# A change to a kernel

A Trainium2 kernel in raw Bass. Each change is traced through the code before it is run; then its result is given, and at the end why.

## The inputs

From the reference program:

~~~python
D_MODEL = 1024
BATCH = 1
SEQ = 1024
DEPTH = 1
N_META = 16
EPS = 1e-6
POOL_WINDOWS = (2, 4, 8, 16)
N_POOL_GROUPS = 4
D_POOL = D_MODEL // 2
POOL_GROUP = D_POOL // N_POOL_GROUPS
N_HEADS = 8
D_LAT = D_MODEL // 8
N_IDX_HEADS = 8
D_IDX = 32
INDEX_SCALE = (N_IDX_HEADS ** -0.5) * (D_IDX ** -0.5)
ATTN_SCALE = D_LAT ** -0.5
Q_BLOCK = 128
TOP_K_MAX = 256
D_CONV = D_MODEL // 2
CONV_WIDTH = 3
N_BRANCH = 3
D_FF = -(-8 * D_MODEL // (3 * 256)) * 256
SPLITS = (D_POOL, N_HEADS * D_LAT, D_LAT, N_IDX_HEADS * D_IDX, D_IDX,
          N_IDX_HEADS, D_CONV, D_CONV, D_CONV, N_BRANCH * D_MODEL)
N_IN = sum(SPLITS)
MEM_LEN = 256
HEAD_DIM = 64
CHUNK = 128
A_GROUPS = 4
A_WIDTH = D_MODEL // 2
A_GROUP_W = A_WIDTH // A_GROUPS
SWA_HEADS = 4
SWA_KV_HEADS = 2
SWA_WIDTH = SWA_HEADS * HEAD_DIM
SWA_KV_WIDTH = SWA_KV_HEADS * HEAD_DIM
WINDOW = 128
MEM_HEADS = 4
MEM_WIDTH = MEM_HEADS * HEAD_DIM
MIX_WIDTH = A_WIDTH + SWA_WIDTH + MEM_WIDTH
N_BUCKETS = 32
NEG = -1e30
def setup_inputs(seed=0):
    out = dict(first_inputs(seed))
    for name, value in second_inputs(seed + 1).items():
        if name != "x":
            out[name + "_2"] = value
    return out
def setup_inputs(seed=0):
    import zlib
    import numpy as np
    out = dict(_drawn_inputs(seed))
    spreads = {}
    factors = {'b_gate': 8.0,
     'kv_norm_g': 3.459,
     'mem_norm_g_2': 8.0,
     'v_norm_g_2': 17.576,
     'v_norm_b_2': 41.808,
     'attn_sinks_2': 129.772,
     'b_spatial_2': 5.51,
     'rel_bias_2': 28.044}
    for name, (base, spread) in spreads.items():
        noise = np.random.default_rng([zlib.crc32(name.encode()), seed]).standard_normal(out[name].shape)
        drawn = base * np.exp(spread * noise) if base else spread * noise
        out[name] = __import__('jax').numpy.asarray(drawn.astype(out[name].dtype))
    for name, factor in factors.items():
        out[name] = (out[name] * factor).astype(out[name].dtype)
    return out
~~~

## The kernel

This version passes the check below. Parts that the changes do not touch are left out, as marked.

~~~python
from contextlib import ExitStack
import numpy as np
import concourse.bass as bass
from concourse import mybir
ALU = mybir.AluOpType
ACT = mybir.ActivationFunctionType
F32 = mybir.dt.float32
F32R = mybir.dt.float32r
P = 128
D = 1024
KD = D // P
S = 1024
META = 16
T = S + META
# ... lines 15 to 20 left out
FC = D_FF // P
BANK = 512
NB = S // P
MEM = 256
DH = 64
# ... lines 26 to 31 left out
HALF = [(0, BANK), (BANK, BANK)]
# ... lines 33 to 47 left out
        tiles.extend((key, j) for j in range(n_tiles))
# ... lines 49 to 84 left out
        ticks.extend((key, j) for j in range(n))
# ... lines 86 to 120 left out
def build(nc, I, out, scratch):
# ... lines 122 to 129 left out
    AT2 = {key: PB2 + n for n, key in enumerate(PANELS2)}
    TICK2 = {key: L2 + n for n, key in enumerate(TICKS2)}
# ... lines 132 to 145 left out
        kind, m = key
        if kind == "wout":
            return I["w_out_2"][0][P * m:P * m + P, :]
        if kind in ("mk", "mv"):
# ... lines 150 to 155 left out
        kind, m = key
        cols = {"c": C0, "kw": KI0, "qi": QI0 + P * m, "u": U0 + P * m, "q": Q0 + P * m, "cb": CB0 + P * m,
                "cc": CC0 + P * m, "cu": CU0 + P * m, "g0": G0 + P * m, "g1": G0 + D + P * m, "g2": G0 + 2 * D + P * m}
        if kind in cols:
# ... lines 160 to 165 left out
    with ExitStack() as ctx:
# ... lines 167 to 174 left out
        x_hi = place("x_hi", [P, KD, T], F32R)
        x_lo = place("x_lo", [P, KD, T], F32R)
        W_RAW = at[0]
        w_raw = place("w_raw", [P, 2, KD * P], F32)
        w_hi = place("w_hi", [P, 2, KD * P], F32R)
        w_lo = place("w_lo", [P, 2, KD * P], F32R)
# ... lines 181 to 212 left out
        mx2 = place("mx2", [P, 2, 4], F32)
# ... lines 214 to 218 left out
        ST = at[0]
# ... lines 220 to 278 left out
        def xb(low, prod, k):
# ... lines 280 to 282 left out
            return (x_lo if low else x_hi)[:, m + k, t0:t0 + BANK]
# ... lines 284 to 298 left out
        def sr(low, s):
            k = s % SLOTS
            if s >= 5 * HJ - 1:
                return (x_lo if low else x_hi)[:, k, BANK:S]
            return x_hi[:, k, 0:BANK] if not low else x_lo[:, k, 0:BANK] if k < 4 else x_hi[:, k + 2, 0:BANK]
# ... lines 304 to 309 left out
        RS = 1152 + 2 * KD * T * 4 + 6 * KD * P * 4
# ... lines 311 to 344 left out
        bias = place("bias", [P, 4, 2 * P], F32, ST + 8 * S)
# ... lines 346 to 351 left out
        p_s = place("p_s", [P, 2, 4, 2 * P], F32, ST + 12 * S)
        p2_hi = place("p2_hi", [P, 2, BANK], F32R, ST + 20 * S)
        p2_lo = place("p2_lo", [P, 2, BANK], F32R, ST + 24 * S)
        z_s = place("z_s", [P, BANK], F32, RS + 32 * S)
# ... lines 356 to 359 left out
        ps = ctx.enter_context(nc.psum_tensor("ps", [P, 8, BANK], F32))
# ... lines 361 to 364 left out
        whi_done, wlo_done, lin_full, pair_full = sem("whi_done"), sem("wlo_done"), sem("lin_full"), sem("pair_full")
# ... lines 366 to 376 left out
        gate_done, y_done, gated, gate_used = sem("gate_done"), sem("y_done"), sem("gated"), sem("gate_used")
# ... lines 378 to 395 left out
        zt_done, b_done = sem("zt_done"), sem("b_done")
        mx_step, pn_step, pt_full = sem("mx_step"), sem("pn_step"), sem("pt_full")
# ... lines 398 to 405 left out
        SCORES = [(b, k0 + ch * w, w, hg) for b in range(NB) for k0, nch, w in pieces(b) for ch in range(nch) for hg in range(2)]
# ... lines 407 to 415 left out
        GROUPS = [(b, g) for b in range(NB) for g in range(2)]
# ... lines 417 to 459 left out
        zs_done, ZS_0 = gate_done, 4 * KD
        zcopy_done, ZCOPY_0 = y_done, 4 * KD
        e2_done, E2_0 = exp_done, 4 * len(GROUPS)
# ... lines 463 to 496 left out
        def released2(key, j):
            kind, m = key
            if kind == "z":
                return (zs_done, ZS_0 + 2 * (m - 4) + j + 1) if m >= 4 else (zcopy_done, ZCOPY_0 + 4 * m + j + 1)
# ... lines 501 to 507 left out
        LIN_AT = {key: n for n, key in enumerate(LINEAR2)}
        def lin_bank(key, j):
            kind, m = key
            return {"mk": 1 + m, "mv": 4 + m}.get(kind, LIN_AT[key, j] % 3)
        def up_released(key):
            kind, n = key
            return {"x2": (x2_copied, X2_0 + n + 1), "mem": (memlo_done, MEMLO_0 + 2 * n + 2), "wsp": (wtlo_done, WTLO_0 + 1),
# ... lines 515 to 520 stand in the diff
        def released(key, j):
            kind, m = key
            if kind in ("g0", "g2"):
                return gate_done, 2 * (m + (KD if kind == "g2" else 0)) + j + 1
            if kind in ("wa", "wc"):
                return y_done, 2 * (m + (KD if kind == "wc" else 0)) + j + 1
# ... lines 527 to 603 left out
        MX = 3 * NB
        def out_weights(k):
            if k < 2:
                p = AT2["wout", k]
                return w_hi[:, p % 2, :], w_lo[:, p % 2, :]
# ... lines 609 to 611 left out
        def _(sp):
# ... lines 613 to 617 left out
            def load(p, src):
                if p >= 2:
                    sp.wait_ge(wlo_done, p - 1)
                dst = w_raw[:, p % 2, 0:width(p)]
                sp.dma_start(dst.rearrange("p (k c) -> p k c", c=P) if len(src.shape) == 3 else dst, src).then_inc(raw_load[p % 2], 16)
# ... lines 623 to 708 left out
            def store_inner(j):
# ... lines 710 to 712 left out
                for k, src in enumerate((a[0], a_cmb[1], a_cmb[0], b[0], a_cmb[3], a_cmb[2], b[1])):
                    sp.dma_start(as_scratch[k, j], src[:, :]).then_inc(as_store[j % 2], 16)
            for n in range(FC):
# ... lines 716 to 731 left out
                else:
                    sp.wait_ge(wdt_done, WDT_DONE_0 + 4 * j + 4)
                    for k, src in enumerate((wt1[:, :], wdr[:, 0, :], wdr[:, 1, :], wdr[:, 2, :])):
                        sp.dma_start(wt_scratch[k, j], src).then_inc(wt_store, 16)
# ... lines 736 to 739 left out
            for s in range(STEPS):
# ... lines 741 to 761 left out
                if s in PANEL_STEPS:
                    key = PANELS2[PANEL_STEPS.index(s)]
                    load(AT2[key], second_source(key))
# ... lines 765 to 780 left out
            for key in PANELS2[6:]:
                load(AT2[key], second_source(key))
                if key == ("sq", 0):
                    sp.wait_ge(skf_done, SKF_0 + 4)
                    sp.dma_start(kd_f[DH:P, 0, :], kd_f[0:DH, 0, :]).then_inc(kd_copies, 16)
                    sp.dma_start(kd_f[0:DH, 1, :], kd_f[DH:P, 1, :]).then_inc(kd_copies, 16)
                if key == ("wout", 2):
                    for n in range(4):
                        sp.wait_ge(x2_store[n], 32)
                    sp.wait_ge(lg_full, LG_0 + len(UNITS2))
                    sp.dma_start(x2_tok[:, :, :], x2_scratch.rearrange("(r p) d -> p r d", p=P)).then_inc(x2_load, 16)
                    sp.wait_ge(pt_full, len(TURN_AT))
                    sp.dma_start(pg[:, :], I["post_norm_g_2"][0].partition_broadcast(P)).then_inc(pg_load, 16)
                    sp.wait_ge(pv_full, PV_0 + len(UNITS2))
# ... lines 795 to 802 left out
        def _(pe):
# ... lines 804 to 809 left out
            def product(key, rhs_hi, rhs_lo, chunks, kd=KD, extra=None, ready=None, behind=None):
                p = PANEL_AT[key]
                s = p % 2
                pe.wait_ge(wlo_done, p + 1)
                for j, (t0, n) in enumerate(chunks):
# ... lines 815 to 825 left out
                    mm.then_inc(lin_full, 1)
# ... lines 827 to 861 left out
            def first_tile(kind, j, group, between=None):
                p = PANEL_AT[kind, 0]
                pe.wait_ge(wlo_done, p + 1)
                pe.wait_ge(xlo_done, KD * group + KD)
                b, (t0, n) = open_tile(TILE_AT[(kind, 0), j]), FULL[j]
                for k in range(KD):
# ... lines 868 to 870 left out
                    if k == KD - 1:
                        mm.then_inc(lin_full, 1)
# ... lines 873 to 884 left out
            for j, (t0, w) in enumerate(FULL):
                b = open_tile(TILE_AT[("csum", 0), j])
                pe.wait_ge(csq_done, j + 1)
                pe.matmul(ps[:, b, 0:w], ones[:, :], c_sq[:, t0:t0 + w], start=True, stop=True).then_inc(lin_full, 1)
# ... lines 889 to 892 left out
            mm.then_inc(lin_full, 1)
            def scores(n):
                blk, k0, w, hg = SCORES[n]
# ... lines 896 to 910 left out
            for m in range(4):
                scored_product("u", m, FULL)
                if m == 2:
                    pe.wait_ge(cn_done, 1)
                    for j, (t0, tiles, _) in enumerate(XGROUPS):
# ... lines 916 to 918 left out
                        mm.then_inc(lin_full, 1)
# ... lines 920 to 922 left out
            pe.wait_ge(wlo_done, p + 1)
            for g in range(4):
                pe.wait_ge(pooled_done, g + 1)
                for j, (t0, w) in enumerate(HALF):
# ... lines 927 to 929 left out
                    mm.then_inc(lin_full, 1)
# ... lines 931 to 958 left out
            def dense(i, parts=(0, 1)):
                key, j = BEHIND[i]
                p, n = PANEL_AT[key], TILE_AT[key, j]
                if 0 in parts:
                    pe.wait_ge(wlo_done, p + 1)
# ... lines 964 to 976 left out
                for k in [k for part in parts for k in range(4 * part, 4 * part + 4)]:
                    for e, (w, r) in enumerate(((w_hi, x_hi), (w_hi, x_lo), (w_lo, x_hi))):
                        mm = pe.matmul(ps[:, tile_bank(key, j), :], w[:, p % 2, P * k:P * k + P], r[:, k, t0:t0 + BANK],
                                       start=k == 0 and e == 0, stop=k == KD - 1 and e == 2)
                if 1 in parts:
                    mm.then_inc(lin_full, 1)
# ... lines 983 to 995 left out
            def weigh(g, r):
# ... lines 997 to 1002 left out
                elif r == 0 and g >= 1:
# ... lines 1004 to 1030 left out
            for m in range(KD):
                product(("wb1", m), x_hi, x_lo, [(BANK, BANK)])
# ... lines 1033 to 1037 left out
            def norm_spread(h):
                pe.wait_ge(diag_done, 4 * h + 4)
                pe.matmul(ps[:, 6 - h, :], ones[:, :], n_diag[:, HALF[h][0]:HALF[h][0] + BANK], start=True, stop=True).then_inc(rs_full, 1)
            for h in range(2):
                for m in range(KD):
                    product(("wo%d" % h, m), x_hi, x_lo, [HALF[h]], ready=KD * h if m == 0 else None)
# ... lines 1044 to 1123 left out
            def final_norm_spread(h, b):
                pe.wait_ge(diag_done, 8 + 4 * h + 4)
                pe.matmul(ps[:, b, :], ones[:, :], n_diag[:, HALF[h][0]:HALF[h][0] + BANK], start=True, stop=True).then_inc(rs_full, 1)
            def linear(key, j, rhs_hi, rhs_lo, t0, n, inside=None):
                p = AT2[key]
                at = LIN_AT[key, j]
                pe.wait_ge(wlo_done, p + 1)
                if at >= 3:
                    pe.wait_ge(*released2(*LINEAR2[at - 3]))
                for k in range(KD):
                    if key == ("au", 0):
                        pe.wait_ge(nlo_odd if k % 2 else nlo_even, 4 * j + k // 2 + 1)
                    for i, (wt, r) in enumerate(((w_hi, rhs_hi), (w_hi, rhs_lo), (w_lo, rhs_hi))):
                        mm = pe.matmul(ps[:, lin_bank(key, j), 0:n], wt[:, p % 2, P * k:P * k + P], r[:, k, t0:t0 + n],
                                       start=k == 0 and i == 0, stop=k == KD - 1 and i == 2)
                    if inside is not None and k == KD // 2:
                        inside()
                mm.then_inc(lin_full, 1)
# ... lines 1142 to 1145 left out
            for s in range(STEPS):
# ... lines 1147 to 1155 left out
                if s in (5 * HJ + 1, 5 * HJ + 3):
                    pe.wait_ge(dn_done, 16)
                    linear(("mk", (s - 5 * HJ) // 2), 0, memt_hi, memt_lo, 0, MEM)
                if s in (6 * HJ + 1, 6 * HJ + 3):
                    pe.wait_ge(dn_done, 24)
                    linear(("mv", (s - 6 * HJ) // 2), 0, memt_hi, memt_lo, 0, MEM)
            def panel2(key):
                for j, (t0, w) in enumerate(HALF):
                    linear(key, j, x_hi, x_lo, t0, w)
# ... lines 1165 to 1171 left out
            def both_panels(j, t0):
                at = [LIN_AT[("au", m), j] for m in range(2)]
                for m in range(2):
                    pe.wait_ge(wlo_done, AT2["au", m] + 1)
                    pe.wait_ge(*released2(*LINEAR2[at[m] - 3]))
                for k in range(KD):
                    pe.wait_ge(nlo_odd if k % 2 else nlo_even, 4 * j + k // 2 + 1)
                    for m in range(2):
                        for i, (wt, r) in enumerate(((w_hi, x_hi), (w_hi, x_lo), (w_lo, x_hi))):
                            mm = pe.matmul(ps[:, at[m] % 3, :], wt[:, AT2["au", m] % 2, P * k:P * k + P], r[:, k, t0:t0 + BANK],
                                           start=k == 0 and i == 0, stop=k == KD - 1 and i == 2)
                        if k == KD - 1:
                            mm.then_inc(lin_full, 1)
# ... lines 1185 to 1187 left out
            linear(("au", 0), 0, x_hi, x_lo, 0, BANK)
# ... lines 1189 to 1204 left out
            linear(("au", 1), 0, x_hi, x_lo, 0, BANK)
# ... lines 1206 to 1226 left out
            for m in range(4):
                linear(("av", m), 0, x_hi, x_lo, 0, BANK, (lambda: turn_values(2 * m - 1)) if m else None)
                linear(("av", m), 1, x_hi, x_lo, BANK, BANK)
                turn_values(2 * m)
            linear(("au", 2), 0, x_hi, x_lo, 0, BANK, lambda: turn_values(7))
# ... lines 1232 to 1235 left out
            linear(("au", 2), 1, x_hi, x_lo, BANK, BANK)
            spatial(0)
            linear(("au", 3), 0, x_hi, x_lo, 0, BANK)
            spatial(1)
            spatial(2)
            linear(("au", 3), 1, x_hi, x_lo, BANK, BANK)
            spatial(3)
            spatial(4)
            linear(("sk", 0), 0, x_hi, x_lo, 0, BANK)
            spatial(5)
            spatial(6)
            linear(("sk", 0), 1, x_hi, x_lo, BANK, BANK)
            spatial(7)
            panel2(("sv", 0))
# ... lines 1250 to 1255 left out
            for kind in ("sq", "mq"):
                for m in range(2):
                    panel2((kind, m))
            for m in range(4, 7):
                panel2(("z", m))
            pe.wait_ge(sqlo_done, SQLO_0 + 4)
            pe.wait_ge(mqlo_done, MQLO_0 + 4)
            pe.wait_ge(kdlo_done, KDLO_0 + 1)
            pe.wait_ge(mklo_done, MKLO_0 + 2)
            pe.wait_ge(svlo_done, SVLO_0 + 4)
            pe.wait_ge(sp_sum, SPSUM_0 + 8)
# ... lines 1267 to 1282 stand in the diff
                pe.wait_ge(pn_done, PN_0 + 4 * n + 4)
                for kc in key_chunks(n):
                    if n >= 1 and (n - 1, kc) in TURN_AT:
                        pe.wait_ge(p2lo_done, P2LO_0 + TURN_AT[n - 1, kc] + 1)
                    for h in range(4):
                        mm = pe.transpose(ps[:, 6 + kc, P * h:P * h + P], p_s[:, n % 2, 2 * (h % 2) + h // 2, P * kc:P * kc + P], ident[:, :])
                    mm.then_inc(pt_full, 1)
            def values2(n):
                blk, kind = UNITS2[n]
                if n >= 1:
                    pe.wait_ge(pvg_done, 2 * n)
                pe.wait_ge(p2lo_done, P2LO_0 + TURN_AT[n, 1] + 1)
                for c in range(2):
                    chunks = key_chunks(n)
                    for kc in chunks:
                        if kind:
                            v_hi, v_lo = mv_hi[:, kc, P * c:P * c + P], mv_lo[:, kc, P * c:P * c + P]
                        else:
                            v_hi, v_lo = vd_hi[:, blk - 1 + kc, c, :], vd_lo[:, blk - 1 + kc, c, :]
                        for i, (a, r) in enumerate(((v_hi, p2_hi), (v_hi, p2_lo), (v_lo, p2_hi))):
# ... lines 1303 to 1317 stand in the diff
                for i, (y, w) in enumerate(((x_hi, hi), (x_lo, hi), (x_hi, lo))):
                    mm = pe.matmul(ps[:, b, :], y[:, k, P * b:P * b + P], w[:, half * BANK:half * BANK + BANK],
                                   start=k == 0 and i == 0, stop=k == KD - 1 and i == 2)
                return mm
            for k in range(KD):
                pe.wait_ge(wlo_done, AT2["wout", k] + 1)
                pe.wait_ge(ylob_done if k % 2 else yloa_done, (YLOB_0 if k % 2 else YLOA_0) + k // 2 + 1)
                for b in ((0, 1, 2, 4, 5, 6, 7, 3) if k == 0 else range(NB)):
                    if k == 0 and b == 3:
                        pe.wait_ge(pvg_done, 2 * len(UNITS2))
                    mm = out_step(0, k, b)
                    if k == KD - 1:
                        mm.then_inc(lin_full, 1)
            for b in range(NB):
# ... lines 1332 to 1334 left out
                mm.then_inc(lin_full, 1)
        @block.scalar
        def _(act):
            def split(p):
# ... lines 1339 to 1341 left out
                if p >= 2:
                    act.wait_ge(lin_full, through(p - 2))
                act.copy(w_hi[:, p % 2, 0:width(p)], w_raw[:, p % 2, 0:width(p)]).then_inc(whi_done, 1)
            def split_behind(key):
                split(PANEL_AT[key] + 2)
            def tile(key, j):
                act.wait_ge(lin_full, TILE_AT[key, j] + 1)
# ... lines 1349 to 1395 left out
            for m in range(2):
                for j, (t0, w) in enumerate(HALF):
# ... lines 1398 to 1433 left out
            def store(kind, m, func, done, stores, dram, bias):
# ... lines 1435 to 1437 left out
                for j, (t0, w) in enumerate(HALF):
                    rectified(kind, m, j, 0)
                    b = tile((kind, m), j)
                    act.activation(ring[:, m % 2, t0:t0 + w], ps[:, b, :], func, bias=bias).then_inc(done, 1)
# ... lines 1442 to 1453 left out
            for g in range(4):
                for j, (t0, w) in enumerate(HALF):
# ... lines 1456 to 1464 left out
            def branch(g, w, i, base):
                for m in range(KD):
                    if base + m >= 2:
                        act.wait_ge(gate_used, base + m - 1)
                    for j, (t0, n) in enumerate(HALF):
                        b = tile((g, m), j)
                        act.activation(stage[:, m % 2, t0:t0 + n], ps[:, b, :], ACT.Sigmoid,
                                       bias=v("b_gate", KD * i + m)).then_inc(gate_done, 1)
                    split_behind((g, m))
                    for j, (t0, n) in enumerate(HALF):
# ... lines 1475 to 1479 left out
            for m in range(4):
# ... lines 1481 to 1491 left out
                for j, (t0, w) in enumerate(HALF):
# ... lines 1493 to 1505 left out
            def exp(g, h):
                nk = block_keys(GROUPS[g][0])
                act.wait_ge(nm_done, 4 * g + h + 1)
                act.activation(logit[:, g % 2, h, 0:nk], logit[:, g % 2, h, 0:nk], ACT.Exp, bias=neg_max[:, g % 2, h:h + 1],
                               scale=ATTN_SCALE, accum_out=row_sum[:, g % 2, h:h + 1]).then_inc(exp_done, 1)
            def evict(i):
                key, j = BEHIND[i]
                m = key[1]
                if key[0] == "g1":
# ... lines 1515 to 1517 left out
                    act.activation(g1_ring[:, m % 2, half(j)], ps[:, b, :], ACT.Sigmoid, bias=v("b_gate", KD + m)).then_inc(g1_done, 1)
# ... lines 1519 to 1567 left out
            for j, (t0, w) in enumerate(HALF):
                if j:
                    act.wait_ge(lin_full, TILE_AT[("wb1", KD - 1), 0] + 1)
# ... lines 1571 to 1575 left out
            def squares(h, m):
                if m >= 2:
                    act.wait_ge(acca_done, 7 * h + max(m - 2, 1))
                elif h:
# ... lines 1580 to 1671 left out
            def tile2(key, j):
                act.wait_ge(lin_full, TICK2[key, j] + 1)
                return lin_bank(key, j)
# ... lines 1675 to 1678 left out
            def behind2(key):
                split(AT2[key] + 2)
# ... lines 1681 to 1685 left out
            def memory_panel(n):
                kind, m = (("mk", 0), ("mk", 1), ("mv", 0), ("mv", 1))[n]
                b = tile2((kind, m), 0)
# ... lines 1689 to 1696 left out
            def normed_high(q):
                m, (t0, w) = q % KD, HALF[q // KD]
# ... lines 1699 to 1727 left out
            for s in range(STEPS):
# ... lines 1729 to 1766 left out
                if s in SPLIT_STEPS:
                    split(AT2[PANELS2[SPLIT_STEPS.index(s)]])
            def v_tile(m, j):
                t0, w = HALF[j]
                b = tile2(("av", m), j)
# ... lines 1772 to 1779 left out
            def u_tile(m, j):
                t0, w = HALF[j]
                b = tile2(("au", m), j)
                act.activation(yz[:, m, t0:t0 + w], ps[:, b, :], ACT.Gelu_apprx_tanh).then_inc(au_done, 1)
            def u_panel(m):
                for j in range(2):
                    u_tile(m, j)
                behind2(("au", m))
# ... lines 1788 to 1822 left out
            for m in range(2):
                u_tile(m, 1)
                behind2(("au", m))
            residual(12)
            for m in range(4):
# ... lines 1828 to 1831 left out
                behind2(("av", m))
# ... lines 1833 to 1840 left out
            for n in range(2):
                b = up(("flip", n))
                act.copy(bias[:, n:n + 3:2, :], ps[:, b, :].rearrange("p (h k) -> p h k", h=2)).then_inc(bias_done, 1)
            u_tile(2, 1)
            behind2(("au", 2))
# ... lines 1846 to 1849 left out
            for j, (t0, w) in enumerate(HALF):
                b = tile2(("sk", 0), j)
                for c in range(2):
                    act.copy(kd_f[DH * c:DH * c + DH, c, t0:t0 + w], ps[DH * c:DH * c + DH, b, :]).then_inc(skf_done, 1)
            behind2(("sk", 0))
            act.wait_ge(sp_done, SP_0 + 8)
            for j, (t0, w) in enumerate(HALF):
                b = tile2(("sv", 0), j)
                act.copy(sv_f[:, t0:t0 + w], ps[:, b, :]).then_inc(svf_done, 1)
            behind2(("sv", 0))
            for n in range(2):
                b = up(("svt", n))
                for u in range(2):
                    act.copy(vd_hi[:, 4 * n:4 * n + 4, :, DH * u:DH * u + DH],
                             ps[:, b, :].rearrange("p (b c d) -> p b c d", b=4, c=2)).then_inc(svhi_done, 1)
            for kind, hi, done in (("sq", sq_hi, sqhi_done), ("mq", mq_hi, mqhi_done)):
                for m in range(2):
                    for j, (t0, w) in enumerate(HALF):
                        b = tile2((kind, m), j)
                        act.copy(hi[:, m, t0:t0 + w], ps[:, b, :]).then_inc(done, 1)
                    behind2((kind, m))
            act.wait_ge(kd_copies, 32)
            act.copy(kd_hi[:, :, :], kd_f[:, :, :]).then_inc(kdhi_done, 1)
            act.wait_ge(kdlo_done, KDLO_0 + 1)
            act.wait_ge(svlo_done, SVLO_0 + 4)
            def exps2(n):
# ... lines 1876 to 1885 stand in the diff
                    act.activation(se2[:, n % 2, :], se2[:, n % 2, :], ACT.Exp).then_inc(b_done, 1)
            for m in range(4, 8):
# ... lines 1888 to 1893 stand in the diff
            def y_high(m):
                act.wait_ge(zt_done, min(2 * m + 2, NB))
# ... lines 1896 to 1924 stand in the diff
                if k < 4:
                    act.wait_ge(lg_full, LG_0 + len(UNITS2))
                else:
                    act.wait_ge(yloa_done, YLOA_0 + (2 if k < 6 else 4))
                    act.wait_ge(ylob_done, YLOB_0 + (2 if k < 6 else 4))
                act.copy(out_weights(k)[0], w_raw[:, p % 2, :]).then_inc(whi_done, 1)
            for m in range(2, 4):
                y_high(m)
            out_high(2)
            y_high(4)
            y_high(5)
            out_high(3)
            y_high(6)
            y_high(7)
            for k in range(4, KD):
                out_high(k)
            for b in range(NB):
                act.wait_ge(lin_full, TICK2[("wout", KD - 1), b] + 1)
# ... lines 1943 to 1948 left out
            for b in range(NB):
                act.wait_ge(lin_full, TICK2[("wout", KD - 1), NB + b] + 1)
# ... lines 1951 to 1958 left out
        def _(dve):
# ... lines 1960 to 1979 left out
            for t0, tiles, w in XGROUPS:
                for c in range(KD):
                    dve.wait_ge(xhi_done, n + 1)
                    dve.scalar_tensor_tensor(out=x_lo[:, c, t0:t0 + w], in0=ps[:, 4 + n % 4, 0:w], scalar=v("norm1_g", c),
                                             in1=x_hi[:, c, t0:t0 + w], op0=ALU.mult, op1=ALU.subtract).then_inc(xlo_done, 1)
                    n += 1
            for m in range(2):
                for j, (t0, w) in enumerate(HALF):
# ... lines 1988 to 1992 left out
            for j, (t0, w) in enumerate(FULL):
                dve.wait_ge(lin_full, TILE_AT[("csum", 0), j] + 1)
# ... lines 1995 to 2011 left out
            for n, (blk, k0, w, hg) in enumerate(SCORES):
                a = SC_AT[blk] + k0
# ... lines 2014 to 2055 left out
            def mask(g, h):
# ... lines 2057 to 2062 left out
                for pc, (k0, nch, w) in enumerate(pieces(blk)):
                    n = base + h * ncp + pc
                    a = SC_AT[blk] + k0
# ... lines 2066 to 2068 left out
                    dve.tensor_tensor_reduce(wide(logit[:, g % 2, h, k0:k0 + nch * w], nch), pair(n, nch, w),
# ... lines 2070 to 2085 left out
            def gated_half(h, m):
# ... lines 2087 to 2089 left out
                dve.wait_ge(lin_full, TILE_AT[key, 0] + 1)
# ... lines 2091 to 2095 left out
            def attended(c):
                dve.wait_ge(ofhi_done, OFHI_0 + c + 1)
                dve.tensor_tensor(x_lo[:, c, 0:BANK], o_f[:, c, :], x_hi[:, c, 0:BANK], ALU.subtract).then_inc(oflo_odd, 1)
# ... lines 2099 to 2103 left out
            for g, (blk, hg) in enumerate(GROUPS):
# ... lines 2105 to 2117 left out
                if blk >= 4:
                    dve.wait_ge(ohi_done, g + 1)
                    dve.tensor_tensor(x_lo[:, 4 * hg:4 * hg + 4, P * blk:P * blk + P],
# ... lines 2121 to 2126 left out
            def mixed_low(j, m):
                dve.wait_ge(mhi_done, KD * j + m + 1)
                dve.tensor_tensor(x_lo[:, m, half(j)], mh[j][:, m, :], x_hi[:, m, half(j)], ALU.subtract).then_inc(mlo_done, 1)
# ... lines 2130 to 2141 left out
            def combined_weights(n):
# ... lines 2143 to 2147 left out
                elif n == 2:
                    dve.wait_ge(*low_w(10))
                elif n:
# ... lines 2151 to 2196 left out
            for h in range(2):
                for m in range(KD):
# ... lines 2199 to 2201 left out
                    dve.wait_ge(lin_full, TILE_AT[key, 0] + 1)
# ... lines 2203 to 2289 left out
            def normed_low(q):
                m, (t0, w) = q % KD, HALF[q // KD]
                dve.wait_ge(nhi_done, q + 1)
                dve.tensor_tensor(x_lo[:, m, t0:t0 + w], normed_tile(q), x_hi[:, m, t0:t0 + w], ALU.subtract).then_inc(nlo_odd, 1)
            def normed_chunk(q):
                m, (t0, w) = q % KD, HALF[q // KD]
# ... lines 2296 to 2317 left out
            def gate_up_pair(n):
# ... lines 2319 to 2324 left out
                for i in range(7):
                    q = 7 * n + i
                    if i == at("P6"):
# ... lines 2328 to 2331 left out
                        elif n == 2:
# ... lines 2333 to 2352 left out
            def down_sums(p):
                for f in range(4):
# ... lines 2355 to 2359 left out
                    elif p == 2:
# ... lines 2361 to 2460 left out
            def ln_stats(n):
# ... lines 2462 to 2467 left out
                for g in range(4):
                    dve.wait_ge(ln_step, 10 * (n // 2) + 4 * (n % 2) + g + 1)
                    dve.bn_aggr(bag[:, n % 2, g, :], bst[:, n % 2, g, :]).then_inc(mx_step if g < 3 else vn_ready, 1)
# ... lines 2471 to 2508 left out
            for n in range(2):
                for u in range(2):
                    dve.wait_ge(svhi_done, SVHI_0 + 2 * n + 2)
                    o = vd_hi[:, 4 * n:4 * n + 4, :, DH * u:DH * u + DH]
                    dve.tensor_tensor(vd_lo[:, 4 * n:4 * n + 4, :, DH * u:DH * u + DH],
                                      ps[:, ub(("svt", n)), :].rearrange("p (b c d) -> p b c d", b=4, c=2), o, ALU.subtract).then_inc(svlo_done, 1)
            for kind, hi, lo, hi_done, before, lo_done in (("sq", sq_hi, sq_lo, sqhi_done, SQHI_0, sqlo_done), ("mq", mq_hi, mq_lo, mqhi_done, MQHI_0, mqlo_done)):
                for m in range(2):
                    for j, (t0, w) in enumerate(HALF):
                        dve.wait_ge(hi_done, before + 2 * m + j + 1)
                        dve.tensor_tensor(lo[:, m, t0:t0 + w], ps[:, lb((kind, m), j), :], hi[:, m, t0:t0 + w], ALU.subtract).then_inc(lo_done, 1)
            dve.wait_ge(bias_done, BIAS_0 + 2)
            dve.wait_ge(sink_done, 1)
            def maxima(n):
                blk, kind = UNITS2[n]
                s_ = n % 2
# ... lines 2525 to 2542 stand in the diff
                dve.tensor_tensor(se2[:, s_, :], sink[:, :], mx2[:, s_, :], ALU.subtract).then_inc(mx_step2, 1)
                dve.tensor_scalar(nm2[:, s_, :], mx2[:, s_, :], -1.0, None, ALU.mult).then_inc(nm2_done, 1)
            def normed(n):
                blk, kind = UNITS2[n]
                s_ = n % 2
                k0 = P if n == 0 else 0
                dve.wait_ge(e2_done, E2_0 + 4 * n + 4)
                if not kind:
                    dve.wait_ge(b_done, blk + 1)
                    dve.tensor_tensor(rs2[:, s_, :], rs2[:, s_, :], se2[:, s_, :], ALU.add).then_inc(pn_step, 1)
                    dve.wait_ge(pn_step, 3 * blk + 1)
                dve.reciprocal(rs2[:, s_, :], rs2[:, s_, :]).then_inc(pn_step, 1)
                dve.wait_ge(pn_step, 3 * blk + 2 + kind)
                for h in range(4):
# ... lines 2557 to 2562 stand in the diff
                dve.wait_ge(zg_done, i + 1)
                dve.tensor_tensor(yz[:, m, t0:t0 + BANK], yz[:, m, t0:t0 + BANK], z_s[:, :], ALU.mult).then_inc(zt_done, 1)
            def gated_values(n):
                blk, kind = UNITS2[n]
                dve.wait_ge(pv_full, PV_0 + n + 1)
                o = ps[:, 3, :].rearrange("p (c u t) -> p c u t", c=2, u=2)
                for u in range(2):
                    y = yz[DH * u:DH * u + DH, 4 + 2 * kind:6 + 2 * kind, P * blk:P * blk + P]
                    dve.tensor_tensor(y, y, o[DH * u:DH * u + DH, :, u, :], ALU.mult).then_inc(pvg_done, 1)
            def y_low(m):
# ... lines 2573 to 2590 stand in the diff
            gated_values(len(UNITS2) - 1)
            z_product(NB - 1)
            for m in range(2, KD, 2):
                y_low(m)
            dve.wait_ge(pg_load, 16)
            for b in range(NB):
# ... lines 2597 to 2614 left out
        def _(pool):
# ... lines 2616 to 2628 left out
            def split(p):
# ... lines 2630 to 2633 left out
                pool.tensor_tensor(w_lo[:, p % 2, 0:n], w_raw[:, p % 2, 0:n], w_hi[:, p % 2, 0:n], ALU.subtract).then_inc(wlo_done, 1)
# ... lines 2635 to 2642 left out
            def sums(g):
# ... lines 2644 to 2646 left out
                src, shift = u_s[:, g % 2], 1
                for i in range(g + 1):
# ... lines 2649 to 2651 left out
                    pool.tensor_tensor(dst[:, lead:T], src[:, lead:T], src[:, lead - shift:T - shift], ALU.add).then_inc(pool_step, 1)
                    src, shift = dst, 2 * shift
# ... lines 2654 to 2695 left out
            for g in range(4):
                for j, (t0, w) in enumerate(HALF):
# ... lines 2698 to 2741 left out
            def attended(c):
                pool.wait_ge(ofhi_done, OFHI_0 + c + 1)
                pool.tensor_tensor(x_lo[:, c, 0:BANK], o_f[:, c, :], x_hi[:, c, 0:BANK], ALU.subtract).then_inc(oflo_even, 1)
# ... lines 2745 to 2767 left out
            def behind2(key):
                split(AT2[key] + 2)
            def normed_low(q):
                m, (t0, w) = q % KD, HALF[q // KD]
                pool.wait_ge(nhi_done, q + 1)
                pool.tensor_tensor(x_lo[:, m, t0:t0 + w], normed_tile(q), x_hi[:, m, t0:t0 + w], ALU.subtract).then_inc(nlo_even, 1)
# ... lines 2774 to 2858 left out
            def with_residual(p, pieces):
                for f in pieces:
# ... lines 2861 to 2866 left out
                    src = {3: d1[:, f, :], 4: d4[f], 5: d4[f], 6: d2[:, f, :]}[p]
                    pool.tensor_tensor(mix[:, m, half(h)], mix[:, m, half(h)], src, ALU.add).then_inc(pre_done, 1)
# ... lines 2869 to 2932 left out
            def y_low(m):
                pool.wait_ge(yhi_done, YHI_0 + m + 1)
                pool.tensor_tensor(x_lo[:, m, 0:S], yz[:, m, :], x_hi[:, m, 0:S], ALU.subtract).then_inc(ylob_done, 1)
            def out_low(k):
                p = AT2["wout", k]
                pool.wait_ge(whi_done, p + 1)
                pool.tensor_tensor(out_weights(k)[1], w_raw[:, p % 2, :], out_weights(k)[0], ALU.subtract).then_inc(wlo_done, 1)
# ... lines 2940 to 2958 left out
def kernel(**inputs):
# ... lines 2960 to 2962 left out
    arrays, I = {}, {}
# ... lines 2964 to 2966 left out
        I[name] = nc.dram_tensor(f"in_{name}", a.shape, mybir.dt.from_np(a.dtype), kind="ExternalInput").ap()
# ... lines 2968 to 2970 left out
    scratch = {name: nc.dram_tensor(f"{name}_scratch", (KD, P, S), F32, kind="Internal").ap() for name in ("q", "g1")}
    scratch["h"] = nc.dram_tensor("h_scratch", (KD, P, S), F32, kind="Internal").ap()
    scratch["xt"] = nc.dram_tensor("xt_scratch", (KD, P, T), F32, kind="Internal").ap()
    scratch["as"] = nc.dram_tensor("as_scratch", (7, FC // 2, P, BANK), F32, kind="Internal").ap()
    scratch["wt"] = nc.dram_tensor("wt_scratch", (4, FC // 2, P, BANK), F32, kind="Internal").ap()
    scratch["x2"] = nc.dram_tensor("x2_scratch", (S, D), F32, kind="Internal").ap()
    scratch["rb"] = nc.dram_tensor("rb_scratch", (4, SWA_SPAN), F32, kind="Internal").ap()
    build(nc, I, out, scratch)
    return run_bass_kernel_spmd(nc, [arrays], core_ids=[0]).results[0]["out_0"]
~~~

## The check

Each version is built for the chip and then run in the instruction-level simulator with its race detector on. The run must end, and the outputs must be finite and agree with the reference within bounds. A version can fail by a data race, a semaphore race, a deadlock, NaN or inf, wrong values, a read of memory that it has not written, or a refusal by the build. The simulator fills memory that was never written with NaN and refuses most reads of bytes that still belong to an earlier tile.

## Change 1, to the kernel above

~~~diff
--- before.py
+++ after.py
@@ -515,6 +515,8 @@
                     "rb": (rb_done, RB_0 + 1), "av": (vn_sub, VSUB_0 + 4 * n + 4), "flip": (bias_done, BIAS_0 + n + 1),
                     "mvt": (mvtlo_done, MVTLO_0 + 1), "sp": (sp_sum, SPSUM_0 + n + 1), "svt": (svlo_done, SVLO_0 + 2 * n + 2)}[kind]
         UNITS2 = [(b, kind) for b in range(NB) for kind in range(2)]
+        def logit_bank(n):
+            return 1 if n and n % 2 == 0 else 4
         def key_chunks(n):
             return [1] if n == 0 else [0, 1]
         TURN_AT = {t: i for i, t in enumerate((n, kc) for n in range(len(UNITS2)) for kc in key_chunks(n))}
@@ -1267,16 +1269,18 @@
             pe.wait_ge(mvtlo_done, MVTLO_0 + 1)
             def logits2(n):
                 blk, kind = UNITS2[n]
-                if n >= 1 and kind:
-                    pe.wait_ge(mx_step, MX + 4 * (n // 2) + 1)
-                elif n >= 1:
-                    pe.wait_ge(e2_done, E2_0 + 4 * n)
+                if n == 1:
+                    pe.wait_ge(e2_done, E2_0 + 4)
+                elif n == 2:
+                    pe.wait_ge(zs_done, ZS_0 + 7)
+                elif n >= 3:
+                    pe.wait_ge(e2_done, E2_0 + 4 * n - 4)
                 q_parts, k_parts = ((mq_hi, mq_lo), (mk_hi, mk_lo)) if kind else ((sq_hi, sq_lo), (kd_hi, kd_lo))
                 a, z = (0, MEM) if kind else (P * max(blk - 1, 0), P * blk + P)
                 for c, (i, (x, y)), u in [(c, e, u) for c in range(2) for e in enumerate(((0, 0), (0, 1), (1, 0))) for u in range(2)]:
                         r0, h = DH * u, 2 * c + u
                         o = 2 * P * c + 2 * P - (z - a)
-                        mm = pe.matmul(ps[:, 4 + h % 2, o:o + z - a], q_parts[x][r0:r0 + DH, c, P * blk:P * blk + P],
+                        mm = pe.matmul(ps[:, logit_bank(n) + h % 2, o:o + z - a], q_parts[x][r0:r0 + DH, c, P * blk:P * blk + P],
                                        k_parts[y][r0:r0 + DH, c, a:z], start=i == 0, stop=i == 2)
                 mm.then_inc(lg_full, 1)
             def turn2(n):
@@ -1303,15 +1307,31 @@
                             mm = pe.matmul(ps[:, 3, 2 * P * c:2 * P * c + 2 * P], a, r[:, kc, 2 * P * c:2 * P * c + 2 * P],
                                            start=kc == chunks[0] and i == 0, stop=kc == chunks[-1] and i == 2)
                 mm.then_inc(pv_full, 1)
+            def z_quarter(n):
+                key, t0 = ("z", n // 4), 2 * P * (n % 4)
+                p = AT2[key]
+                pe.wait_ge(wlo_done, p + 1)
+                if n == 0:
+                    pe.wait_ge(zs_done, ZS_0 + 8)
+                else:
+                    pe.wait_ge(zcopy_done, ZCOPY_0 + n)
+                for k in range(KD):
+                    for i, (wt, r) in enumerate(((w_hi, x_hi), (w_hi, x_lo), (w_lo, x_hi))):
+                        mm = pe.matmul(ps[:, 0, 0:2 * P], wt[:, p % 2, P * k:P * k + P], r[:, k, t0:t0 + 2 * P],
+                                       start=k == 0 and i == 0, stop=k == KD - 1 and i == 2)
+                mm.then_inc(lin_full, 1)
             logits2(0)
-            panel2(("z", 7))
+            linear(("z", 7), 0, x_hi, x_lo, *HALF[0])
+            logits2(1)
+            linear(("z", 7), 1, x_hi, x_lo, *HALF[1])
+            logits2(2)
             for n in range(len(UNITS2)):
-                if n + 1 < len(UNITS2):
-                    logits2(n + 1)
-                turn2(n)
                 if n >= 1:
                     values2(n - 1)
-                linear(("z", n // 4), n % 4, x_hi, x_lo, 2 * P * (n % 4), 2 * P)
+                turn2(n)
+                z_quarter(n)
+                if n + 3 < len(UNITS2):
+                    logits2(n + 3)
             values2(len(UNITS2) - 1)
             def out_step(half, k, b):
                 hi, lo = out_weights(k)
@@ -1876,10 +1896,10 @@
                 blk, kind = UNITS2[n]
                 k0 = P if n == 0 else 0
                 act.wait_ge(nm2_done, NM2_0 + n + 1)
-                if n >= 2 and kind:
+                if n >= 2:
                     act.wait_ge(pt_full, TURN_AT[n - 2, 1] + 1)
                 for h in range(4):
-                    src = ps[:, 4 + h // 2, 2 * P * (h % 2):2 * P * (h % 2) + 2 * P] if kind else p_s[:, n % 2, h, k0:2 * P]
+                    src = ps[:, logit_bank(n) + h // 2, 2 * P * (h % 2) + k0:2 * P * (h % 2) + 2 * P]
                     act.activation(p_s[:, n % 2, h, k0:2 * P], src, ACT.Exp, bias=nm2[:, n % 2, h:h + 1], scale=DH ** -0.5 if kind else 1.0,
                                    accum_out=rs2[:, n % 2, h:h + 1]).then_inc(e2_done, 1)
                 if not kind:
@@ -1888,6 +1908,8 @@
                 if m == 7:
                     exps2(0)
                 for j, (t0, w) in enumerate(HALF):
+                    if m == 7 and j == 1:
+                        exps2(1)
                     b = tile2(("z", m), j)
                     act.activation(yz[:, m, t0:t0 + w], ps[:, b, :], ACT.Silu).then_inc(zs_done, 1)
                 behind2(("z", m))
@@ -1896,29 +1918,29 @@
                 if m >= 4:
                     act.wait_ge(pvg_done, 2 * len(UNITS2))
                 act.copy(x_hi[:, m, 0:S], yz[:, m, :]).then_inc(yhi_done, 1)
+            def z_copied(n):
+                act.wait_ge(lin_full, TICK2[("z", n // 4), n % 4] + 1)
+                if n >= 2 and n % 2 == 0:
+                    act.wait_ge(zt_done, n // 2)
+                o = 2 * P * (n % 2)
+                act.copy(z_s[:, o:o + 2 * P], ps[:, 0, 0:2 * P]).then_inc(zcopy_done, 1)
             for n in range(len(UNITS2)):
-                if n % 2 == 0:
-                    exps2(n + 1)
                 for kc in key_chunks(n):
                     act.wait_ge(pt_full, TURN_AT[n, kc] + 1)
                     if n >= 1:
                         act.wait_ge(pv_full, PV_0 + n)
                     act.copy(p2_hi[:, kc, :], ps[:, 6 + kc, :]).then_inc(p2hi_done, 1)
-                if n % 2 and n + 1 < len(UNITS2):
-                    exps2(n + 1)
-                m, j = n // 4, n % 4
-                b = tile2(("z", m), j)
-                if n >= 2 and n % 2 == 0:
-                    act.wait_ge(zt_done, n // 2)
-                act.copy(z_s[:, 2 * P * (n % 2):2 * P * (n % 2) + 2 * P], ps[:, b, 0:2 * P]).then_inc(zcopy_done, 1)
+                if n + 2 < len(UNITS2):
+                    exps2(n + 2)
+                z_copied(n)
                 if n + 1 == len(UNITS2):
                     y_high(0)
                     y_high(1)
                 if n % 2:
                     act.wait_ge(zcopy_done, ZCOPY_0 + n + 1)
                     act.activation(z_s[:, :], z_s[:, :], ACT.Silu).then_inc(zg_done, 1)
-                if j == 3:
-                    behind2(("z", m))
+                if n % 4 == 3:
+                    behind2(("z", n // 4))
             def out_high(k):
                 p = AT2["wout", k]
                 act.wait_ge(raw_load[p % 2], 16 * (p // 2 + 1))
@@ -2525,18 +2547,17 @@
                 k0 = P if n == 0 else 0
                 first = MX + 4 * (n // 2) + (3 if kind else 0)
                 dve.wait_ge(lg_full, LG_0 + n + 1)
-                lg = ps[:, 4:6, :].rearrange("p u (c k) -> p (u c) k", c=2)
+                b = logit_bank(n)
+                lg = ps[:, b:b + 2, :].rearrange("p u (c k) -> p (u c) k", c=2)
                 if kind:
                     dve.tensor_reduce(mx2[:, s_, :], lg, mybir.AxisListType.X, ALU.max).then_inc(mx_step, 1)
                     dve.wait_ge(mx_step, first + 1)
                     dve.tensor_scalar(nm2[:, s_, :], mx2[:, s_, :], -(DH ** -0.5), None, ALU.mult).then_inc(nm2_done, 1)
                     return
-                if n >= 2:
-                    dve.wait_ge(pt_full, TURN_AT[n - 2, 1] + 1)
-                dve.scalar_tensor_tensor(out=p_s[:, s_, :, k0:2 * P], in0=lg[:, :, k0:2 * P], scalar=DH ** -0.5, in1=bias[:, :, k0:2 * P],
+                dve.scalar_tensor_tensor(out=lg[:, :, k0:2 * P], in0=lg[:, :, k0:2 * P], scalar=DH ** -0.5, in1=bias[:, :, k0:2 * P],
                                          op0=ALU.mult, op1=ALU.add).then_inc(mx_step, 1)
                 dve.wait_ge(mx_step, first + 1)
-                dve.tensor_reduce(mx2[:, s_, :], p_s[:, s_, :, k0:2 * P], mybir.AxisListType.X, ALU.max).then_inc(mx_step, 1)
+                dve.tensor_reduce(mx2[:, s_, :], lg[:, :, k0:2 * P], mybir.AxisListType.X, ALU.max).then_inc(mx_step, 1)
                 dve.wait_ge(mx_step, first + 2)
                 dve.tensor_tensor(mx2[:, s_, :], mx2[:, s_, :], sink[:, :], ALU.max).then_inc(mx_step, 1)
                 dve.wait_ge(mx_step, first + 3)
@@ -2557,6 +2578,7 @@
                     dve.tensor_scalar(p_s[:, s_, h, k0:2 * P], p_s[:, s_, h, k0:2 * P], rs2[:, s_, h:h + 1], None, ALU.mult).then_inc(pn_done, 1)
             maxima(0)
             normed(0)
+            maxima(1)
             dve.wait_ge(zs_done, ZS_0 + 8)
             def z_product(i):
                 m, t0 = i // 2, BANK * (i % 2)
@@ -2573,18 +2595,18 @@
                 dve.wait_ge(yhi_done, YHI_0 + m + 1)
                 dve.tensor_tensor(x_lo[:, m, 0:S], yz[:, m, :], x_hi[:, m, 0:S], ALU.subtract).then_inc(yloa_done, 1)
             for n in range(len(UNITS2)):
-                if n + 1 < len(UNITS2):
-                    maxima(n + 1)
+                if n + 2 < len(UNITS2):
+                    maxima(n + 2)
                 if n >= 1:
                     gated_values(n - 1)
+                if n >= 2 and n % 2 == 0:
+                    z_product(n // 2 - 1)
                 for kc in key_chunks(n):
                     t = TURN_AT[n, kc]
                     dve.wait_ge(p2hi_done, P2HI_0 + t + 1)
                     if n >= 1:
                         dve.wait_ge(pv_full, PV_0 + n)
                     dve.tensor_tensor(p2_lo[:, kc, :], ps[:, 6 + kc, :], p2_hi[:, kc, :], ALU.subtract).then_inc(p2lo_done, 1)
-                if n >= 2 and n % 2 == 0:
-                    z_product(n // 2 - 1)
                 if n + 1 < len(UNITS2):
                     normed(n + 1)
             y_low(0)
~~~

### Trace

1. The hunks in order.
 - A new `logit_bank(n)`: 1 for even n of 2 and up, otherwise 4. Logits therefore use PSUM banks 1-2 or 4-5.
 - `logits2` gets new waits (`e2_done`, `zs_done`) and that bank.
 - A new `z_quarter` puts all sixteen quarter products in bank 0. The PE loop becomes values, turn, quarter, logits two further ahead.
 - `exps2` reads PSUM for both kinds and always waits `pt_full` from n=2.
 - ACT runs `exps2(1)` between the two z7 tiles, then `exps2(n + 2)` in the loop, and `z_copied` reads bank 0.
 - `maxima` adds the bias in place in PSUM instead of into `p_s`.
 - DVE runs `maxima(1)` early and `maxima(n + 2)` in the loop, and moves `z_product` ahead of the `p2_lo` work.

2. Are banks 0, 1 and 2 free when taken over? `linear` uses `LIN_AT % 3`, so the PE calls are counted: mk, mv 4; au0 and au1 4 (8); av 8 (16); au2 and au3 4 (20); sk 2 (22); sv 2 (24); sq 4 (28); mq 4 (32); z4 to z6 6 (38). So z7 tile 0 is number 38, bank 2; z7 tile 1 is 39, bank 0; z6 tile 1 is 37, bank 1. `zs_done` at `ZS_0 + 7` covers z4 to z6 (six) and z7 tile 0, so banks 1 and 2 have been read when `logits2(2)` writes them. z7 tile 1 in bank 0 is untouched by logits. `z_quarter(0)` waits `ZS_0 + 8`, which is that tile's eviction. The takeover is exact.

3. Reuse of logit banks. `logits2(1)` rewrites banks 4-5 after `E2_0 + 4`, the four activations of unit 0; those waited `nm2_done`, which follows DVE's reads and in-place write. `logits2(3)` waits `E2_0 + 8` (units 0 and 1), `logits2(4)` waits 12 (unit 2 of banks 1-2), `logits2(9)` waits 32 (units 0 to 7), and `logits2(15)` waits 56 (units 0 to 13). Each is the previous tenant of that pair. ACT and DVE do not meet in a bank: `exps2(n)` waits `NM2_0 + n + 1`, and `maxima(n+2)` waits `lg_full` behind those `e2_done` waits. The Trainium skill's PSUM page makes any two engines on one bank × quadrant an error, and no such pair is left unordered here.

4. Accumulation flags in banks 1-2. The loop is c outer, then e, then u, with bank base + u. c=0 stops before c=1 starts in that bank, so clearing its bits harms no open group. The two row tiles r0=0 and 64 go to different banks, the condition for row tiles. `z_quarter` has one group in bank 0. Sound.

5. Do the in-place operands and layouts agree? `lg` indexes (u c): head index 2u+c lies at bank b+u, columns 256c. ACT reads `logit_bank(n) + h // 2`, `2 * P * (h % 2) + k0`, the same map. For n=0, `o = 256c + 128`, and every reader uses k0=128, so unwritten columns are not read. For n=1, a=0 and z=256 fill all. The `scalar_tensor_tensor` has one PSUM input (`bias` is SBUF) and an fp32 PSUM output, legal for VectorE. The reduce follows `mx_step` at first+1, so the read after write is fenced.

6. `mx_step` counts: even units add 3, odd units add 1, and `maxima` still runs in order 0, 1, 2, ... First is MX for n=0, MX+3 for n=1, MX+4 for n=2, MX+31 for n=15. The counts agree. `pn_step` is unchanged since `normed` keeps its order.

7. Two-slot buffers with `maxima` one unit further ahead: could `maxima(n+2)` overwrite `nm2`, `mx2` or `se2` of unit n too early? `normed(n)` precedes it on DVE and waited `E2_0 + 4n + 4`, plus `b_done` for even n. So ACT has read `nm2` and `se2`; `normed`'s own `se2` read was followed by a `pn_step` wait. For `p_s` and `rs2`, `exps2(n+2)` waits `TURN_AT[n, 1] + 1`; that transpose waited `PN_0 + 4n + 4`, so normalisation and transposes of unit n are complete. For n=2 the value is 1, right for the single chunk of unit 0.

8. First write of `p_s` moves from DVE to ACT, and unit 1's earlier. The writes follow `nm2_done`, itself behind `lg_full` and the block of PE waits (`sp_sum`, `svlo_done` and others), the condition the former DVE write had. No new exposure to older tenants appears.

9. Deadlock, start. PE: `logits2(0)`, z7 tile 0, `logits2(1)` needs `exps2(0)`. ACT runs `exps2(0)` needing only `maxima(0)`, then the Silu of z7 tile 0, then `exps2(1)`, needing `maxima(1)`. DVE has that before its `ZS_0 + 8` wait. z7 tile 1 needs z6 tile 0 released. Then `logits2(2)`, `turn2(0)` after `normed(0)`, `z_quarter(0)`, `logits2(3)`. All proceed.

10. Middle trip, n=6. DVE `maxima(8)` needs `logits2(8)`, at the end of PE trip 5, which needs `exps2(6)` from ACT trip 4. `gated_values(5)` needs `values2(5)`, now first in PE trip 6, which needs p2 halves of trip 5. `z_product(2)` needs `zg_done` 3 from ACT trip 5, behind `z_copied(5)` and `z_quarter(5)`. ACT trip 6 takes copies after `turn2(6)`, `exps2(8)` after `maxima(8)`, then `z_copied(6)` waits `zt_done` 3, issued before DVE's `p2_lo` work. No trip needs a later one.

11. End. `z_quarter(15)` waits zcopy 15, that is `z_copied(14)`, which waits `zt_done` 7 from `z_product(6)` at DVE trip 14. `z_product(7)` follows the loop. `lin_full` order is z7 tiles then quarters, matching `TICK2`; logits use `lg_full`. `z_s` halves are rewritten only after `zt_done` n/2.

12. Output stage: `out_step` writes banks 0, 1, 2, 4 after `yloa_done`. `y_low(0)` follows the DVE loop and `y_high(0)`, which follows all `exps2`, p2 copies and `z_copied(15)`. Every reader of those banks is covered; bank 3 has its `pvg_done` wait. `y_high(0)` overwrites `x_hi` after quarter 15 is complete.

13. Removed wait: `logits2(15)` formerly waited `MX + 29`, unit 14's bias addition. Now `lg_full` at 16 does not imply that `bias` has been read for the last time. SP loads `x2_tok` on that count. Does `x2_tok` overlap `bias` (`ST + 8 * S` to `ST + 12 * S`)? Its placement is left out. It cannot overlap the adjacent `p_s`, still live then, and 32 KiB equals the four sq/mq tensors. The question stays open but weak. The `pg` load waits all of `pt_full`, which implies the last `maxima`.

14. Weighing: banks, counts, slots and cross-engine order all close on printed lines. The riskiest new access is `logits2(2)` in banks 1-2, closed by `pe.wait_ge(zs_done, ZS_0 + 7)` with z7 tile 1 in bank 0. The one residue is the unseen placement of `x2_tok` against `bias`, a possible race. The forecast is a pass.

Verdict before the run: it passes the check (chance of passing: 86 in 100).

### Result

The version passed the check. It also gave the right result on a Trainium2 chip.

## Why change 1 passed

A near version failed with a data race:

~~~text
PsumBankConflict: PSUM bank conflict (core 0): PE WRITE(ps) and the earlier Activation READ(ps) both use PSUM bank 0, partitions 0-31, and nothing orders them: the earlier instruction is Activation instruction #1293 and engine PE is only synchronized with Activation instructions through #1287.
Prior Instruction I-17364 : ACT TensorCopy wait:S[lin_full]>=238 out=[dt.float32@z_s_236_set:[[512, 128], [1, 256]]] in=[dt.float32@ps_set:[[4096, 128], [1, 256]]]  update:S[y_done]++1
[cut]
~~~

From that version to this one:

~~~diff
--- before.py
+++ after.py
@@ -1309,14 +1309,14 @@
                 mm.then_inc(pv_full, 1)
             def z_quarter(n):
-                key, t0, o = ("z", n // 4), 2 * P * (n % 4), 2 * P * (n % 2)
+                key, t0 = ("z", n // 4), 2 * P * (n % 4)
                 p = AT2[key]
                 pe.wait_ge(wlo_done, p + 1)
-                if n < 2:
+                if n == 0:
                     pe.wait_ge(zs_done, ZS_0 + 8)
                 else:
-                    pe.wait_ge(zcopy_done, ZCOPY_0 + n - 1)
+                    pe.wait_ge(zcopy_done, ZCOPY_0 + n)
                 for k in range(KD):
                     for i, (wt, r) in enumerate(((w_hi, x_hi), (w_hi, x_lo), (w_lo, x_hi))):
-                        mm = pe.matmul(ps[:, 0, o:o + 2 * P], wt[:, p % 2, P * k:P * k + P], r[:, k, t0:t0 + 2 * P],
+                        mm = pe.matmul(ps[:, 0, 0:2 * P], wt[:, p % 2, P * k:P * k + P], r[:, k, t0:t0 + 2 * P],
                                        start=k == 0 and i == 0, stop=k == KD - 1 and i == 2)
                 mm.then_inc(lin_full, 1)
@@ -1327,11 +1327,8 @@
             logits2(2)
             for n in range(len(UNITS2)):
-                if n + 1 == len(UNITS2):
-                    z_quarter(n)
                 if n >= 1:
                     values2(n - 1)
                 turn2(n)
-                if n + 1 < len(UNITS2):
-                    z_quarter(n)
+                z_quarter(n)
                 if n + 3 < len(UNITS2):
                     logits2(n + 3)
@@ -1927,9 +1924,6 @@
                     act.wait_ge(zt_done, n // 2)
                 o = 2 * P * (n % 2)
-                act.copy(z_s[:, o:o + 2 * P], ps[:, 0, o:o + 2 * P]).then_inc(zcopy_done, 1)
+                act.copy(z_s[:, o:o + 2 * P], ps[:, 0, 0:2 * P]).then_inc(zcopy_done, 1)
             for n in range(len(UNITS2)):
-                if n + 1 == len(UNITS2):
-                    z_copied(n)
-                    y_high(0)
                 for kc in key_chunks(n):
                     act.wait_ge(pt_full, TURN_AT[n, kc] + 1)
@@ -1939,7 +1933,7 @@
                 if n + 2 < len(UNITS2):
                     exps2(n + 2)
-                if n + 1 < len(UNITS2):
-                    z_copied(n)
-                else:
+                z_copied(n)
+                if n + 1 == len(UNITS2):
+                    y_high(0)
                     y_high(1)
                 if n % 2:
~~~

The easiest place to break is bank 0, which every `z_quarter` writes and every `z_copied` reads. In the passing version quarter n waits `pe.wait_ge(zcopy_done, ZCOPY_0 + n)`, so copies 0 to n-1 have all finished before PE touches the bank again. Quarter 0 waits `ZS_0 + 8`, the Silu of the second z7 tile.

The near version split the bank into halves, `o = 2 * P * (n % 2)`, and waited only `ZCOPY_0 + n - 1`, or for n = 1 only `ZS_0 + 8`. Copy n-1 could then still be reading its half while PE wrote the other. The message shows this: an ACT TensorCopy of 256 columns from the start of `ps` into `z_s`, updating `y_done`, the semaphore behind `zcopy_done`. That is an even quarter; the unnamed PE write is likely the next odd one.

The message applies a per-bank rule, and the PSUM page agrees: two engines on one bank × quadrant collide even at disjoint columns. Halves therefore buy no overlap.

The logit pairs obey the same rule: `E2_0 + 4 * n - 4` covers units 0 to n-2, and unit n-2 is the last tenant of that pair, while `zs_done, ZS_0 + 7` frees banks 1 and 2 for `logits2(2)`.

The trace in hindsight. The forecast was right. Steps 2 and 3 decided most of it, showing the takeover of banks 1 and 2 and the reuse of both logit pairs to be ordered.

The place where the near version broke was only half covered: step 2 closed bank 0 for quarter 0, and step 11 quoted the wait for "zcopy 15" against deadlock, not as the guard between each copy and the next write.

Step 2 assumed the order of `LINEAR2`, and steps 11 and 12 relied on `TICK2`; the order behind both is left out. Step 13's 32 KiB for `x2_tok` follows from the printed (S, D) F32 scratch and its rearrange; that it lies over the sq/mq tensors was a guess, since its placement is left out. The pass settles its doubt about `bias` as far as the race detector goes; on the chip, one right result shows no failure there.

To carry over. When a change has TensorE refill a PSUM bank that another engine drains, check that its wait covers the latest read anywhere in that bank, since disjoint columns of one bank × quadrant still collide.
